# Regrouping the gate table's one-hot and PSUM slots: two slots of eight tokens in place of four slots of four

A Trainium2 kernel in raw Bass, reviewed for correctness before it was run.

## The reference

~~~python
import jax, jax.numpy as jnp
from jax import lax
import numpy as np
D_MODEL = 2048
BATCH = 1
SEQ = 512
DEPTH = 1
N_META = 16
RMS_EPS = 1e-6
HEAD_DIM = 128
ATT_Q_HEADS = 8
ATT_KV_HEADS = 2
ATT_GROUP = ATT_Q_HEADS // ATT_KV_HEADS
WINDOW = 128
ATT_BLOCK = 128
ROPE_THETA = 500000.0
ROPE_DIM = HEAD_DIM // 4
HGRN_HEADS = 8
HGRN_DK = 128
HGRN_DV = 128
HGRN_CHUNK = 64
ATT_WIDTH = ATT_Q_HEADS * HEAD_DIM
HGRN_WIDTH = HGRN_HEADS * HGRN_DV
MIX_WIDTH = ATT_WIDTH + HGRN_WIDTH
Q_COLS = ATT_Q_HEADS * HEAD_DIM
KV_COLS = ATT_KV_HEADS * HEAD_DIM
HK = HGRN_HEADS * HGRN_DK
HV = HGRN_HEADS * HGRN_DV
IN_SPLITS = [Q_COLS, KV_COLS, KV_COLS, HK, HK, HV, HV]
IN_COLS = sum(IN_SPLITS)
PEER_HEADS = 8
PEER_NKEYS = 128
PEER_N = PEER_NKEYS * PEER_NKEYS
PEER_DKEY = 256
PEER_DHALF = PEER_DKEY // 2
PEER_TOPK = 16
PEER_TOKEN_BLOCK = 128
kernel_name = "hymba_swa_sink_hgrn2_peer_block"
def rms_norm(x, g):
    xf = x.astype(jnp.float32)
    y = xf * lax.rsqrt(jnp.mean(xf * xf, axis=-1, keepdims=True) + RMS_EPS)
    return (y * g.astype(jnp.float32)).astype(x.dtype)
def partial_rope(x, pos):
    half = ROPE_DIM // 2
    inv = ROPE_THETA ** (-jnp.arange(0, ROPE_DIM, 2, dtype=jnp.float32) / ROPE_DIM)
    ang = pos.astype(jnp.float32)[:, None] * inv[None, :]
    cos = jnp.cos(ang)[None, :, None, :]
    sin = jnp.sin(ang)[None, :, None, :]
    xr = x[..., :ROPE_DIM].astype(jnp.float32)
    x1, x2 = xr[..., :half], xr[..., half:]
    rot = jnp.concatenate([x1 * cos - x2 * sin, x2 * cos + x1 * sin], axis=-1)
    return jnp.concatenate([rot.astype(x.dtype), x[..., ROPE_DIM:]], axis=-1)
def sliding_window_sink_attention(q, k, v, sinks):
    B, L = q.shape[0], q.shape[1]
    pad = ATT_BLOCK - N_META
    Lp = L + pad
    nb = Lp // ATT_BLOCK
    padw = ((0, 0), (pad, 0), (0, 0), (0, 0))
    qb = jnp.pad(q, padw).reshape(B, nb, ATT_BLOCK, ATT_KV_HEADS, ATT_GROUP, HEAD_DIM)
    kb = jnp.pad(k, padw).reshape(B, nb, ATT_BLOCK, ATT_KV_HEADS, HEAD_DIM)
    vb = jnp.pad(v, padw).reshape(B, nb, ATT_BLOCK, ATT_KV_HEADS, HEAD_DIM)
    def with_meta_and_band(t, tb):
        prev = jnp.concatenate([jnp.zeros_like(tb[:, :1]), tb[:, :-1]], axis=1)
        meta = jnp.broadcast_to(t[:, None, :N_META], (B, nb, N_META, ATT_KV_HEADS, HEAD_DIM))
        return jnp.concatenate([meta, prev, tb], axis=2)
    keys = with_meta_and_band(k, kb)
    vals = with_meta_and_band(v, vb)
    qpos = (jnp.arange(Lp) - pad).reshape(nb, ATT_BLOCK)
    kpos = jnp.concatenate([qpos - ATT_BLOCK, qpos], axis=-1)
    rel = qpos[:, :, None] - kpos[:, None, :]
    band_mask = (rel >= 0) & (rel < WINDOW) & (kpos[:, None, :] >= N_META)
    meta_mask = jnp.arange(N_META)[None, None, :] <= qpos[:, :, None]
    mask = jnp.concatenate([meta_mask, band_mask], axis=-1)
    scale = HEAD_DIM ** -0.5
    scores = jnp.einsum('bnqhgd,bnkhd->bhgnqk', qb, keys).astype(jnp.float32) * scale
    scores = jnp.where(mask, scores, -jnp.inf)
    sink = jnp.broadcast_to(sinks.astype(jnp.float32).reshape(1, ATT_KV_HEADS, ATT_GROUP, 1, 1, 1),
                            scores.shape[:-1] + (1,))
    probs = jax.nn.softmax(jnp.concatenate([scores, sink], axis=-1), axis=-1)[..., :-1]
    out = jnp.einsum('bhgnqk,bnkhd->bnqhgd', probs.astype(v.dtype), vals)
    return out.reshape(B, Lp, ATT_WIDTH)[:, pad:]
def _hgrn2_chunk_step(state, inp):
    q, lf, kk, v = inp
    C = q.shape[2]
    b = jnp.cumsum(lf, axis=2)
    causal = jnp.tril(jnp.ones((C, C), dtype=bool))
    diff = b[:, :, :, None, :] - b[:, :, None, :, :]
    decay = jnp.exp(jnp.where(causal[None, None, :, :, None], diff, -jnp.inf))
    scores = jnp.einsum('bhtsk,bhsk->bhts', q[:, :, :, None, :] * decay, kk)
    o = (jnp.einsum('bhts,bhsv->bhtv', scores, v)
         + jnp.einsum('bhtk,bhkv->bhtv', q * jnp.exp(b), state))
    b_last = b[:, :, -1:, :]
    new_state = (jnp.exp(b_last[:, :, 0, :])[..., None] * state
                 + jnp.einsum('bhsk,bhsv->bhkv', kk * jnp.exp(b_last - b), v))
    return new_state, o
def hgrn2_mixer(hq, hf, hi, hg, lb, norm_g):
    B, L = hq.shape[0], hq.shape[1]
    out_dtype = hi.dtype
    lbf = lb.astype(jnp.float32)
    z = hf.astype(jnp.float32)
    logf = jnp.log(lbf + (1.0 - lbf) * jax.nn.sigmoid(z))
    kgate = (1.0 - lbf) * jax.nn.sigmoid(-z)
    q = jax.nn.silu(hq.astype(jnp.float32))
    v = hi.astype(jnp.float32)
    pad = HGRN_CHUNK - N_META
    Lp = L + pad
    nc = Lp // HGRN_CHUNK
    def chunks(t, d):
        t = jnp.pad(t, ((0, 0), (pad, 0), (0, 0)))
        return t.reshape(B, nc, HGRN_CHUNK, HGRN_HEADS, d).transpose(1, 0, 3, 2, 4)
    xs = (chunks(q, HGRN_DK), chunks(logf, HGRN_DK), chunks(kgate, HGRN_DK), chunks(v, HGRN_DV))
    s0 = jnp.zeros((B, HGRN_HEADS, HGRN_DK, HGRN_DV), jnp.float32)
    _, o = lax.scan(_hgrn2_chunk_step, s0, xs)
    o = o.transpose(1, 0, 3, 2, 4).reshape(B, Lp, HGRN_HEADS, HGRN_DV)[:, pad:]
    o = rms_norm(o, norm_g.reshape(HGRN_HEADS, HGRN_DV)).reshape(B, L, HV)
    return (o * jax.nn.silu(hg.astype(jnp.float32))).astype(out_dtype)
def peer_ffn(x, w_q, sub_keys, u, v):
    B, S, D = x.shape
    T = B * S
    xt = x.reshape(T, D)
    q = (xt @ w_q).reshape(T, PEER_HEADS, 2, PEER_DHALF)
    s = jnp.einsum('thcd,hcnd->thcn', q, sub_keys).astype(jnp.float32)
    s1v, s1i = lax.top_k(s[:, :, 0], PEER_TOPK)
    s2v, s2i = lax.top_k(s[:, :, 1], PEER_TOPK)
    cand = (s1v[..., :, None] + s2v[..., None, :]).reshape(T, PEER_HEADS, PEER_TOPK * PEER_TOPK)
    cidx = (s1i[..., :, None] * PEER_NKEYS + s2i[..., None, :]).reshape(T, PEER_HEADS, PEER_TOPK * PEER_TOPK)
    top_s, top_pos = lax.top_k(cand, PEER_TOPK)
    eidx = jnp.take_along_axis(cidx, top_pos, axis=-1)
    gates = jax.nn.softmax(top_s, axis=-1)
    nblk = T // PEER_TOKEN_BLOCK
    xb = xt.reshape(nblk, PEER_TOKEN_BLOCK, D)
    eb = eidx.reshape(nblk, PEER_TOKEN_BLOCK, PEER_HEADS * PEER_TOPK)
    gb = gates.reshape(nblk, PEER_TOKEN_BLOCK, PEER_HEADS * PEER_TOPK)
    def block(args):
        xs, es, gs = args
        a = jnp.einsum('td,ted->te', xs, u[es])
        hact = (jax.nn.gelu(a.astype(jnp.float32)) * gs).astype(xs.dtype)
        return jnp.einsum('te,ted->td', hact, v[es])
    out = lax.map(block, (xb, eb, gb))
    return out.reshape(B, S, D)
def setup_inputs(seed: int = 0) -> dict:
    key = jax.random.key(seed)
    ks = jax.random.split(key, 16)
    f32 = jnp.float32
    def nrm(k, shape, scale):
        return jax.random.normal(k, shape, f32) * scale
    return {
        "x": nrm(ks[0], (BATCH, SEQ, D_MODEL), 1.0),
        "meta_tokens": nrm(ks[1], (N_META, D_MODEL), 1.0),
        "hgrn_lb_logits": nrm(ks[2], (DEPTH + 1, HK), 0.5),
        "ln_mix_g": 1.0 + nrm(ks[3], (DEPTH, D_MODEL), 0.02),
        "w_in": nrm(ks[4], (DEPTH, D_MODEL, IN_COLS), D_MODEL ** -0.5),
        "q_norm_g": 1.0 + nrm(ks[5], (DEPTH, HEAD_DIM), 0.02),
        "k_norm_g": 1.0 + nrm(ks[6], (DEPTH, HEAD_DIM), 0.02),
        "attn_sinks": nrm(ks[7], (DEPTH, ATT_Q_HEADS), 0.5),
        "hgrn_norm_g": 1.0 + nrm(ks[8], (DEPTH, HV), 0.02),
        "w_out": nrm(ks[9], (DEPTH, MIX_WIDTH, D_MODEL), MIX_WIDTH ** -0.5),
        "ln_ffn_g": 1.0 + nrm(ks[10], (DEPTH, D_MODEL), 0.02),
        "peer_w_q": nrm(ks[11], (DEPTH, D_MODEL, PEER_HEADS * PEER_DKEY), D_MODEL ** -0.5),
        "peer_sub_keys": nrm(ks[12], (DEPTH, PEER_HEADS, 2, PEER_NKEYS, PEER_DHALF), PEER_DHALF ** -0.5),
        "peer_u": nrm(ks[13], (DEPTH, PEER_N, D_MODEL), D_MODEL ** -0.5),
        "peer_v": nrm(ks[14], (DEPTH, PEER_N, D_MODEL), 0.25),
    }
def reference(x, meta_tokens, hgrn_lb_logits, ln_mix_g, w_in, q_norm_g, k_norm_g, attn_sinks,
              hgrn_norm_g, w_out, ln_ffn_g, peer_w_q, peer_sub_keys, peer_u, peer_v):
    B, S, D = x.shape
    meta = jnp.broadcast_to(meta_tokens[None].astype(x.dtype), (B, N_META, D))
    h = jnp.concatenate([meta, x], axis=1)
    L = S + N_META
    pos = jnp.arange(L)
    lbs = jnp.cumsum(jax.nn.softmax(hgrn_lb_logits.astype(jnp.float32), axis=0), axis=0)
    split_at = list(np.cumsum(IN_SPLITS)[:-1])
    for l in range(DEPTH):
        hn = rms_norm(h, ln_mix_g[l])
        proj = hn @ w_in[l]
        aq, ak, av, hq, hf, hi, hg = jnp.split(proj, split_at, axis=-1)
        aq = partial_rope(rms_norm(aq.reshape(B, L, ATT_Q_HEADS, HEAD_DIM), q_norm_g[l]), pos)
        ak = partial_rope(rms_norm(ak.reshape(B, L, ATT_KV_HEADS, HEAD_DIM), k_norm_g[l]), pos)
        av = av.reshape(B, L, ATT_KV_HEADS, HEAD_DIM)
        att = sliding_window_sink_attention(aq, ak, av, attn_sinks[l])
        rec = hgrn2_mixer(hq, hf, hi, hg, lbs[l], hgrn_norm_g[l])
        h = h + jnp.concatenate([att, rec], axis=-1) @ w_out[l]
        if l == DEPTH - 1:
            h = h[:, N_META:]
        h = h + peer_ffn(rms_norm(h, ln_ffn_g[l]), peer_w_q[l], peer_sub_keys[l], peer_u[l], peer_v[l])
    return h
_drawn_inputs = setup_inputs
def setup_inputs(seed=0):
    import zlib
    import numpy as np
    out = dict(_drawn_inputs(seed))
    spreads = {}
    factors = {'ln_mix_g': 3.263,
     'q_norm_g': 8.0,
     'k_norm_g': 8.0,
     'attn_sinks': 8.0,
     'hgrn_norm_g': 13.053,
     'ln_ffn_g': 26.136}
    for name, (base, spread) in spreads.items():
        noise = np.random.default_rng([zlib.crc32(name.encode()), seed]).standard_normal(out[name].shape)
        drawn = base * np.exp(spread * noise) if base else spread * noise
        out[name] = __import__('jax').numpy.asarray(drawn.astype(out[name].dtype))
    for name, factor in factors.items():
        out[name] = (out[name] * factor).astype(out[name].dtype)
    return out
~~~

## The kernel before

This version passed the check below.

Parts that the change does not touch are left out, as marked.

~~~python
import itertools
from contextlib import ExitStack
import numpy as np
import concourse.bass as bass
from concourse import mybir
ALU = mybir.AluOpType
ACT = mybir.ActivationFunctionType
AX = mybir.AxisListType
F32 = mybir.dt.float32
F32R = mybir.dt.float32r
U32 = mybir.dt.uint32
U8 = mybir.dt.uint8
P = 128
D = 2048
DC = D // P
T = 512
TB = T // P
M = 16
L = M + T
HD = 128
QH, KVH = 8, 2
GROUP = QH // KVH
RH = 8
ROPE = 32
HALF = ROPE // 2
EPS = 1e-6
SCALE = HD ** -0.5
BAND = 2 * P
KEYS = M + BAND
NEG = -1e30
LEVELS = 7
PH, NK, TOPK = 8, 128, 16
PC = 512
KB = 1024
DENSE_TB = 3
TD = DENSE_TB * P
BASE = 16512
# ... lines 38 to 67 left out
def norm_rows(nc, tag, tiles, scaled_tiles, meta, gain, parts, columns, ident, place, kb, stream,
# ... lines 69 to 72 left out
    with ExitStack() as ctx:
        def sem(name):
            used.append(ctx.enter_context(nc.semaphore(f"{tag}_{name}")))
# ... lines 76 to 86 left out
        banks = [ctx.enter_context(nc.psum_tensor(f"{tag}_bank{b}", [P, TB, P], F32)) for b in range(NORM_BANKS)]
        meta_bank = ctx.enter_context(nc.psum_tensor(f"{tag}_meta_bank", [P, DC, M], F32))
# ... lines 89 to 190 left out
NORM_BANKS = 6
SPAN = 2
STEPS = DC // SPAN
QSPAN, QSTEPS = 2 * SPAN, STEPS // 2
RAW = 4
class Stream:
    def __init__(self, nc, tag, place, kb, src, span=SPAN, parts_kb=None):
# ... lines 198 to 203 left out
        self.loaded = [nc.alloc_semaphore(f"{tag}_loaded{i}") for i in range(RAW)]
        self.high, self.low, self.used = (nc.alloc_semaphore(f"{tag}_{name}")
# ... lines 206 to 258 left out
META_PIECES, PLAIN_PIECES, TURNED_PIECES = 3, 4, 4
NAT_PIECES = META_PIECES + PLAIN_PIECES
PIECES = NAT_PIECES + TURNED_PIECES
ORDER = [2, 7, 8, 0, 1, 9, 10, 3, 4, 5, 6]
GATE_PIECE = PIECES - 2
META_LAG = GATE_PIECE - META_PIECES - 1
KV_PIECE, HI_PIECE, Q_PIECE, HG_PIECE = 0, 1, 3, 5
def project(nc, place, kb, stream, hn, nat, nat_meta, meta_row, turned, cst, spent):
# ... lines 267 to 269 left out
    with ExitStack() as ctx:
        def sem(name):
            used.append(ctx.enter_context(nc.semaphore(f"proj_{name}")))
# ... lines 273 to 276 left out
        banks = [ctx.enter_context(nc.psum_tensor(f"proj_bank{b}", [P, PC], F32)) for b in range(4)]
        meta_bank = ctx.enter_context(nc.psum_tensor("proj_meta", [P, PC], F32))
        turn_bank = ctx.enter_context(nc.psum_tensor("proj_turn", [P, 4, M], F32))
# ... lines 280 to 532 left out
HEAD_HALVES = slice(0, RH // 2), slice(RH // 2, RH)
def attend(nc, place, kb, nat, nat_meta, turned_rows, keys, logs, mix, cst, load_keep, keep_in, spent):
    pairs = GROUP * TB // 2
    qk = GROUP + 1
    with ExitStack() as ctx:
        def sem(name):
            return ctx.enter_context(nc.semaphore(f"att_{name}"))
# ... lines 540 to 558 left out
        s_bank = [ctx.enter_context(nc.psum_tensor(f"att_s{b}", [P, 2, PC], F32)) for b in range(2)]
        t_bank = ctx.enter_context(nc.psum_tensor("att_t", [P, 2, PC], F32))
        o_bank = [ctx.enter_context(nc.psum_tensor(f"att_o{b}", [P, 2, HD], F32)) for b in range(2)]
# ... lines 562 to 746 left out
GRAM_BANKS = 3
GRAM_AHEAD, OUT_AHEAD, HALF_AHEAD = 2, 2, 2
def recur(nc, place, kb, spare_kb, nat, nat_meta, turned, keys, logs, mix, cst, stream, stat):
    grams = LEVELS + 1
    with ExitStack() as ctx:
        def sem(name):
            return ctx.enter_context(nc.semaphore(f"rec_{name}"))
        def bank(name, shape):
            return ctx.enter_context(nc.psum_tensor(f"rec_{name}", shape, F32))
        gaps = place("rec_gaps", [P, 2, T], F32, kb + 33)
        decays = place("rec_decays", [P, 2, T], F32, kb + 37)
        halves = place("rec_halves", [P, 2, T], F32, kb + 41)
# ... lines 759 to 801 left out
        def _(pool):
            def head(h, hb):
                b_real = logs[:, h, M:L]
                def gap(l):
                    m = P >> (l + 1)
                    b, d = split(b_real, l), split(gaps[:, turn(hb, l), :], l)
                    edge = b[:, :, 0, m - 1:m].to_broadcast([P, T // (2 * m), m])
                    pool.wait_ge(decay_ready, h * LEVELS + (l + 1))
# ... lines 810 to 823 left out
        def _(act):
# ... lines 825 to 835 left out
            def head(h, hb):
# ... lines 837 to 846 left out
                for l in range(LEVELS):
                    b = turn(hb, l)
                    act.wait_ge(gap_ready, h * LEVELS + (l + 1))
                    act.wait_ge(half_ready, h * LEVELS + (l + 1))
                    act.activation(decays[:, b, :], gaps[:, b, :], ACT.Exp)\
                        .then_inc(decay_ready, 1)
                    if l == 1:
# ... lines 854 to 979 left out
OUT_PIECES = D // PC
AHEAD = DC // 2
TURN_AFTER = {1: (8, 10), 2: (10, 13), 3: (13, 16)}
def mix_out(nc, place, stream, mix, mixT, h, x, cst, sums, next_stream, nat, stat):
    hi, lo = mixT
    with ExitStack() as ctx:
        def sem(name):
            return ctx.enter_context(nc.semaphore(f"out_{name}"))
# ... lines 988 to 992 left out
        t_bank = [ctx.enter_context(nc.psum_tensor(f"out_t{b}", [P, TB, P], F32)) for b in range(4)]
        banks = [ctx.enter_context(nc.psum_tensor(f"out_bank{b}", [P, PC], F32)) for b in range(4)]
# ... lines 995 to 1105 left out
HC = 2 * PH
WIDE, NARROW = 4, 4
CANDS = WIDE * TOPK + (TOPK - WIDE) * NARROW
HEAD_LINKS = 4 + 1 + 4 + 5 + 1
def route(nc, place, kb, stream, xT, picks, cst, plain_stored):
    with ExitStack() as ctx:
        def sem(name):
            return ctx.enter_context(nc.semaphore(f"route_{name}"))
        qT = place("route_qT", [P, 2, T], F32, kb)
        sc = place("route_scores", [P, 4, TB, NK], F32, kb + 4)
        rest = place("route_rest", [P, 2, TB, NK], F32, kb + 12)
        cand = place("route_cand", [P, TB, CANDS], F32, kb + 16)
        cand_rest = place("route_cand_rest", [P, TB, CANDS], F32, kb + 18)
# ... lines 1119 to 1121 left out
        idx_f = place("route_idx_f", [P, 2, 2, TB, TOPK], F32, kb + 37)
        best = place("route_best", [P, TB, TOPK], F32, kb + 38)
        pos = place("route_pos", [P, 4, TB, TOPK], U32, kb + 38.25)
        quarterf = place("route_quarterf", [P, 4, TB, TOPK], F32, kb + 39.25)
        pos_f = place("route_pos_f", [P, 2, TB, TOPK], F32, kb + 40.25)
        total = place("route_total", [P, 2, TB, PH], F32, kb + 40.75)
        q_done, q_out, s_done, s_out = sem("q_done"), sem("q_out"), sem("s_done"), sem("s_out")
        chain, scores_used, shifted, exp_done = (sem("chain"), sem("scores_used"), sem("shifted"),
                                                 sem("exp_done"))
        places_met, hot_done, waited = sem("places_met"), sem("hot_done"), sem("waited")
        q_bank = [[ctx.enter_context(nc.psum_tensor(f"route_q{s}{k}", [P, T], F32))
                   for k in range(2)] for s in range(2)]
        s_bank = [[ctx.enter_context(nc.psum_tensor(f"route_s{s}{k}", [P, TB, NK], F32))
                   for k in range(2)] for s in range(2)]
        block = ctx.enter_context(nc.Block())
        def each_head(eng, head, peeled):
            for m in range(peeled):
                head(m, m % 2, True)
            with eng.Fori(peeled // 2, PH // 2) as i:
                for s in range(2):
                    head(i * 2 + s, s, False)
        @block.sync
        def _(sp):
            stream.load_rest(sp, PH)
        @block.gpsimd
        def _(pool):
            def weigh(m, s):
                pool.wait_ge(places_met, m - 1)
                for c in range(2):
                    last = pool.tensor_tensor(
                        hot[:, s, c], hot[:, s, c],
                        idx_f[:, s, c].unsqueeze(2).to_broadcast([P, TB, TOPK, TOPK]), ALU.mult)
                last.then_inc(hot_done, 1)
            def head(m, s, first):
                for g in range(QSTEPS):
                    if not (first and m == 0 and g < 2):
                        stream.split_low(pool, m, g)
                    if g == 1 and not first:
                        weigh(m, s)
            each_head(pool, head, 2)
            weigh(PH, 0)
            weigh(PH + 1, 1)
        @block.tensor
        def _(pe):
            stream.start_free(pe)
            def scores(m, s, wait_bank=True):
                for k in range(2):
                    pe.wait_ge(q_out, m * 2 + (k - 1))
                    if wait_bank:
                        pe.wait_ge(s_out, m * 2 + (k - 5))
                    for tb in range(TB):
                        last = pe.matmul(s_bank[s][k][:, tb, :], qT[:, k, tb * P:(tb + 1) * P],
                                         cst["sub_keys"][:, m * 2 + (k - 2), :],
                                         start=True, stop=True)
                    last.then_inc(s_done, 1)
            def head(m, s, first):
                for g in range(QSTEPS):
                    stream.await_step(pe, m, g)
                    for at in range(QSPAN):
                        c = g * QSPAN + at
                        for k in range(2):
                            if c == 0 and not (first and m < 2):
                                pe.wait_ge(q_out, m * 2 + (k - 3))
                            w = [part[:, k * P:(k + 1) * P] for part in stream.parts(g, at)]
                            last = product(pe, q_bank[s][k][:, :].rearrange("p (b t) -> p b t", t=P), w, [x[:, :, c, :] for x in xT],
                                           c == 0, c == DC - 1)
                            if c == DC - 1 and k == 0:
                                last.then_inc(q_done, 1)
                    stream.release(last)
                    if g == 0 and not (first and m == 0):
                        scores(m, 1 - s, not (first and m < 3))
            each_head(pe, head, 4)
            scores(PH, 1)
        @block.scalar
        def _(act):
            def empty_scores(m, s, wait_place=True):
                for k in range(2):
                    act.wait_ge(s_done, m * 2 + (k - 1))
                    if wait_place and k == 0:
                        act.wait_ge(scores_used, m - 2)
                    act.copy(sc[:, 2 * s + k], s_bank[s][k][:, :, :]).then_inc(s_out, 1)
            def head(m, s, first, last=False):
                if not (first and m == 0):
                    stream.split_high(act, m, 1)
                stream.split_high(act, m, 2)
                if not (first and m == 0):
                    empty_scores(m, 1 - s, not (first and m < 3))
                stream.split_high(act, m, 3)
                if not last:
                    stream.split_high(act, m + 1, 0)
                act.wait_ge(q_done, m + 1)
                if not (first and m == 0):
                    act.wait_ge(s_done, m * 2)
                act.copy(qT[:, 0, :], q_bank[s][0][:, :]).then_inc(q_out, 1)
                stream.await_piece(act, m)
                act.copy(qT[:, 1, :], q_bank[s][1][:, :]).then_inc(q_out, 1)
            for m in range(4):
                head(m, m % 2, True)
            with act.Fori(2, PH // 2 - 1) as i:
                for s in range(2):
                    head(i * 2 + s, s, False)
            head(PH - 2, 0, False)
            head(PH - 1, 1, False, True)
            empty_scores(PH, 1)
            act.wait_ge(shifted, 1)
            act.activation(picks[2][:, :, :], picks[2][:, :, :], ACT.Exp).then_inc(exp_done, 1)
        @block.vector
        def _(dve):
            count = Count(dve, chain)
            link = count.link
            def take_wait():
                dve.sem_inc(waited, 1)
            def top16(rows, rests, values, places):
                take_wait()
                for part in range(2):
                    cols = slice(8 * part, 8 * part + 8)
                    src = rows if part == 0 else rests
                    for r, v in zip(src, values):
                        last = dve.max(out=v[:, cols], in_=r)
                    link(last)
                    take_wait()
                    for r, v, p in zip(src, values, places):
                        last = dve.max_index(out=p[:, cols], in_max=v[:, cols], in_values=r)
                    if part == 0:
                        for r, t, v in zip(rows, rests, values):
                            last = dve.match_replace(out=t, in_to_replace=v[:, cols],
                                                     in_values=r, imm_value=-3.0e38)
                    link(last)
                    take_wait()
            def keep(m, s):
                dve.wait_ge(hot_done, m)
                for c in range(2):
                    last = dve.tensor_reduce(picks[c][:, :, pl(m * TOPK - TOPK, TOPK)], hot[:, s, c],
                                             AX.X, ALU.add)
                link(last)
            def head(m, s, first):
                dve.wait_ge(s_out, m * 2 + 2)
                both = [(c, tb) for c in range(2) for tb in range(TB)]
                top16([sc[:, 2 * s + c, tb, :] for c, tb in both],
                      [rest[:, c, tb, :] for c, tb in both],
                      [val[:, c, tb, :] for c, tb in both], [idx[:, c, tb, :] for c, tb in both])
                dve.sem_inc(scores_used, 1)
                dve.tensor_copy(idx_f[:, s], idx[:, :, :, :])
                for ranks, width, at in ((slice(0, WIDE), TOPK, 0),
                                         (slice(WIDE, TOPK), NARROW, WIDE * TOPK)):
                    rows = ranks.stop - ranks.start
                    last = dve.tensor_tensor(
                        cand[:, :, at:at + rows * width].rearrange("p b (i j) -> p b i j", j=width),
                        val[:, 0, :, ranks].unsqueeze(3).to_broadcast([P, TB, rows, width]),
                        val[:, 1, :, 0:width].unsqueeze(2).to_broadcast([P, TB, rows, width]),
                        ALU.add)
                link(last)
                tiles = range(TB)
                top16([cand[:, b, :] for b in tiles], [cand_rest[:, b, :] for b in tiles],
                      [best[:, b, :] for b in tiles], [pos[:, 0, b, :] for b in tiles])
                dve.tensor_copy(picks[2][:, :, pl(m * TOPK, TOPK)], best[:, :, :])
                dve.tensor_scalar(pos[:, 1], pos[:, 0], 4, None, ALU.logical_shift_right)
                dve.tensor_scalar(pos[:, 2], pos[:, 0], 2, None, ALU.logical_shift_right)
                dve.tensor_scalar(pos[:, 3], pos[:, 0], NARROW - 1, None, ALU.bitwise_and)
                link(dve.tensor_scalar(pos[:, 0], pos[:, 0], TOPK - NARROW, None, ALU.bitwise_and))
                link(dve.tensor_copy(quarterf[:, :, :, :], pos[:, :, :, :]))
                link(dve.scalar_tensor_tensor(pos_f[:, 0], quarterf[:, 2], -(WIDE * TOPK // NARROW - WIDE),
                                              quarterf[:, 1], ALU.add, ALU.max))
                link(dve.scalar_tensor_tensor(pos_f[:, 1], pos_f[:, 0], WIDE - 0.5, quarterf[:, 0],
                                              ALU.is_lt, ALU.mult))
                link(dve.tensor_tensor(pos_f[:, 1], pos_f[:, 1], quarterf[:, 3], ALU.add))
                if not (first and m == 0):
                    keep(m, 1 - s)
                for c in range(2):
                    last = dve.tensor_tensor(
                        hot[:, s, c].rearrange("p b n r -> p (b n) r"),
                        pos_f[:, c].rearrange("p b n -> p (b n)").unsqueeze(2)
                        .to_broadcast([P, TB * TOPK, TOPK]),
                        cst["iota"][:, 0:TOPK].unsqueeze(1).to_broadcast([P, TB * TOPK, TOPK]),
                        ALU.is_equal)
                last.then_inc(places_met, 1)
            dve.wait_ge(plain_stored, 16)
            head(0, 0, True)
            head(1, 1, True)
            with dve.Fori(1, PH // 2) as i:
                count.enter(i - 1, 2 * HEAD_LINKS)
                for s in range(2):
                    head(i * 2 + s, s, False)
                count.leave(PH // 2 - 1)
            gates = picks[2][:, :, :].rearrange("p b (h n) -> p b h n", n=TOPK)
            tops = total[:, 0]
            link(dve.tensor_copy(tops, gates[:, :, :, 0]))
            dve.tensor_tensor(gates, gates, tops.unsqueeze(3).to_broadcast([P, TB, PH, TOPK]),
                              ALU.subtract).then_inc(shifted, 1)
            keep(PH, 1)
            dve.wait_ge(exp_done, 1)
            link(dve.tensor_reduce(total[:, 1], gates, AX.X, ALU.add))
            link(dve.reciprocal(total[:, 1], total[:, 1]))
            dve.tensor_tensor(gates, gates, total[:, 1].unsqueeze(3)
                              .to_broadcast([P, TB, PH, TOPK]), ALU.mult)
SLOTS, SLOT_TOKENS = 4, 4
TABLE_TOKENS = 64
PARTS = TD // TABLE_TOKENS
def gate_table(nc, place, stages, stored, hot, picks, picksT, table, cst, at_turned, sparse):
    run = SLOTS * SLOT_TOKENS
    slots_of_part = TABLE_TOKENS // SLOT_TOKENS
    with ExitStack() as ctx:
        def sem(name):
            return ctx.enter_context(nc.semaphore(f"table_{name}"))
        turned, turned_out = sem("turned"), sem("turned_out")
        gated, picks_kept = sem("gated"), sem("picks_kept")
        banks_done, banks_out = sem("banks_done"), sem("banks_out")
        apart, matched = sem("apart"), sem("matched")
        minus = place("table_minus", [P, TD + SLOTS * SLOT_TOKENS], F32, 206)
        gaps = place("table_gaps", [P, 2, SLOT_TOKENS, NK], F32, 88)
        t_bank = [ctx.enter_context(nc.psum_tensor(f"table_t{b}", [P, TB, P], F32)) for b in range(3)]
        banks = [ctx.enter_context(nc.psum_tensor(f"table_b{b}", [P, SLOT_TOKENS, NK], F32))
                 for b in range(SLOTS)]
        block = ctx.enter_context(nc.Block())
        @block.sync
        def _(sp):
            sp.wait_ge(turned, 3)
            sp.wait_ge(picks_kept, 2)
            at_turned(sp)
            with sp.Fori(0, PARTS // 2) as q:
                for s in range(2):
                    sp.wait_ge(banks_out, q * (2 * slots_of_part) + (slots_of_part * (s + 1) + SLOTS))
                    sp.dma_start(table[q * 2 + s], stages[s][:]).then_inc(stored[s], 16)
        @block.tensor
        def _(pe):
            pe.sem_inc(banks_done, SLOTS)
            for k in range(3):
                for tb in range(TB):
                    last = pe.transpose(t_bank[k][:, tb, :], picks[k][:, tb, :], cst["ident"][:, :])
                last.then_inc(turned, 1)
            with pe.Fori(0, TD // run) as i:
                for s in range(SLOTS):
                    pe.wait_ge(gated, i * SLOTS + (s + 1))
                    if s % 2:
                        pe.wait_ge(matched, i * (SLOTS // 2) + (s // 2 + 1))
                    pe.wait_ge(banks_out, i * SLOTS + (s + 1))
                    for j in range(SLOT_TOKENS):
                        last = pe.matmul(banks[s][:, j, :], hot[:, s, 1, j, :], hot[:, s, 0, j, :],
                                         start=True, stop=True)
                    last.then_inc(banks_done, 1)
        @block.vector
        def _(dve):
            last = TB - 1
            dve.scalar_tensor_tensor(sparse["experts"][:, :], picks[0][:, last, :], float(NK),
                                     picks[1][:, last, :], ALU.mult, ALU.add).then_inc(picks_kept, 1)
            dve.tensor_copy(sparse["gates"][:, :], picks[2][:, last, :]).then_inc(picks_kept, 1)
            for k in range(3):
                dve.wait_ge(turned, k + 1)
                dve.tensor_copy(picksT[:, k, :], t_bank[k][:, :, :].rearrange("p b t -> p (b t)"))\
                    .then_inc(turned_out, 1)
            dve.wait_ge(turned_out, 3)
            dve.tensor_scalar(minus[:, :], picksT[:, 0, 0:TD + run], -1.0, None, ALU.mult).then_inc(apart, 1)
            with dve.Fori(0, TD // run) as i:
                for s in range(SLOTS):
                    dve.wait_ge(banks_done, i * SLOTS + (s + 1))
                    start = i * run + s * SLOT_TOKENS
                    if s % 2 == 0:
                        dve.tensor_tensor(hot[:, s, 0],
                                          cst["iota"][:, :].unsqueeze(1).to_broadcast([P, SLOT_TOKENS, NK]),
                                          picksT[:, 0, pl(start, SLOT_TOKENS)].unsqueeze(2)
                                          .to_broadcast([P, SLOT_TOKENS, NK]), ALU.is_equal)
                    for j in range(SLOT_TOKENS):
                        gated_hot = dve.tensor_scalar(hot[:, s, 1, j, :], cst["iota"][:, :],
                                                      picksT[:, 1, pl(start + j, 1)],
                                                      picksT[:, 2, pl(start + j, 1)],
                                                      ALU.is_equal, ALU.mult)
                    gated_hot.then_inc(gated, 1)
        @block.scalar
        def _(act):
            act.sem_inc(banks_out, SLOTS)
            def match(s, start, count):
                gap = gaps[:, s // 2]
                for j in range(SLOT_TOKENS):
                    last = act.activation(gap[:, j, :], cst["iota"][:, :], ACT.Square,
                                          bias=minus[:, pl(start + s * SLOT_TOKENS + j, 1)])
                last.then_inc(apart, 1)
                act.wait_ge(apart, count + 1)
                act.activation(hot[:, s, 0], gap[:, :, :], ACT.Relu, bias=1.0, scale=-1.0)\
                    .then_inc(matched, 1)
            act.wait_ge(apart, 1)
            for s in range(1, SLOTS, 2):
                match(s, 0, s // 2 + 1)
            for q in range(PARTS):
                if q >= 2:
                    act.wait_ge(stored[q % 2], 16 * (q // 2))
                with act.Fori(0, TABLE_TOKENS // run) as i:
                    for s in range(SLOTS):
                        act.wait_ge(banks_done, i * SLOTS + (slots_of_part * q + s + SLOTS + 1))
                        act.copy(stages[q % 2][:, :, pl(i * run + s * SLOT_TOKENS, SLOT_TOKENS)],
                                 banks[s][:, :, :].rearrange("p t i -> p i t"))\
                            .then_inc(banks_out, 1)
                        if s % 2:
                            rounds = TABLE_TOKENS // run * q + 1
                            match(s, i * run + rounds * run, i * 2 + (2 * rounds + s // 2 + 1))
HALF_D = D // 2
KEYS_OF_MACRO = 4
MACROS = NK // KEYS_OF_MACRO
STEPS_OF_MACRO = 8
CHUNKS = 2 * STEPS_OF_MACRO
TASKS = 2 * STEPS_OF_MACRO
FIRST_MIX = MACROS // 2
RAW_SLOTS, ROW_SLOTS, NOW = 4, 4, 4
SPLITS = (("v", 0), ("u", 2), ("u", 3), ("v", 1), ("u", 4), ("v", 2), ("v", 3), ("u", 5))
def experts(nc, place, h, xT, raw, loaded, loads, table, table_stored, out, sparse):
    xh, xl = xT
    load_u, load_v = loads
    with ExitStack() as ctx:
        def sem(name):
            return ctx.enter_context(nc.semaphore(f"exp_{name}"))
        uh = place("exp_uh", [P, 2, DC, P], F32R, 32)
        ul = place("exp_ul", [P, 2, DC, P], F32R, 48)
        vh = place("exp_vh", [P, 2, KEYS_OF_MACRO, PC], F32R, 128)
        vl = place("exp_vl", [P, 2, KEYS_OF_MACRO, PC], F32R, 144)
        ah = place("exp_ah", [P, KEYS_OF_MACRO, TD], F32R, 160)
        al = place("exp_al", [P, KEYS_OF_MACRO, TD], F32R, 166)
        gates = place("exp_gates", [P, 2, TD], F32, 192)
        act_f = place("exp_act", [P, 2, TD], F32, 195)
        rows = [place(f"exp_rows{s}", [P, HALF_D], F32, kb) for s, kb in enumerate((88, 92, 172, 200))]
        dots = place("exp_dots", [P, 2, P], F32, 199)
        weights = place("exp_weights", [P, P], F32, 204)
        now = place("exp_now", [P, 2, NOW], U32, 204.5)
        gates_in = [sem(f"gates_in{b}") for b in range(2)]
        high, low = sem("high"), sem("low")
        a_done, gelu_done, weighted, a_high, a_split = (sem("a_done"), sem("gelu_done"),
                                                        sem("weighted"), sem("a_high"), sem("a_split"))
        o_done, o_out, stored = sem("o_done"), sem("o_out"), sem("stored")
        now_ready, waited, task_done = sem("now_ready"), sem("waited"), sem("task_done")
        rows_in = [sem(f"rows_in{s}") for s in range(ROW_SLOTS)]
        dots_summed, dots_open, weights_ready = sem("dots_summed"), sem("dots_open"), sem("weights_ready")
        a_bank = [ctx.enter_context(nc.psum_tensor(f"exp_a{b}", [P, T], F32)) for b in range(2)]
        o_bank = [ctx.enter_context(nc.psum_tensor(f"exp_o{b}", [P, PC], F32)) for b in range(2 * DENSE_TB)]
        block = ctx.enter_context(nc.Block())
        units = DENSE_TB * (D // PC)
        def wait(eng, s, value):
            if not isinstance(value, int) or value > 0:
                eng.wait_ge(s, value)
        def is_last(m):
            return isinstance(m, int) and m == MACROS - 1
        def split_of(m, step):
            kind, which = SPLITS[step]
            return None if kind == "u" and which >= KEYS_OF_MACRO and is_last(m) else (kind, which)
        def chunk_of(m, step, half):
            return 2 * step + half - (2 if is_last(m) and step > KEYS_OF_MACRO else 0)
        def run(eng, macro, between=None):
            macro(0, "dot")
            with eng.Fori(1, FIRST_MIX) as m:
                macro(m, "dot")
            if between:
                between()
            with eng.Fori(FIRST_MIX, MACROS - 1) as m:
                macro(m, "mix")
            macro(MACROS - 1, "mix")
        def pick(m, kind, t):
            return m * (TASKS // 2) + (t // 2 - (P if kind == "mix" else 0))
        def part(tile, kind, which, half):
            if kind == "u":
                return tile[:, which % 2, half * (DC // 2):(half + 1) * (DC // 2), :]\
                    .rearrange("p c e -> p (c e)")
            return tile[:, which % 2, 2 * half:2 * half + 2, :].rearrange("p k d -> p (k d)")
        @block.sync
        def _(sp):
            def macro(m, kind):
                for step, half in itertools.product(range(STEPS_OF_MACRO), range(2)):
                    split = split_of(m, step)
                    if split is not None:
                        c = chunk_of(m, step, half)
                        sp.wait_ge(low, m * CHUNKS + (c + 1))
                        kind_of, which = split
                        if kind_of == "u":
                            load_u(sp, m * KEYS_OF_MACRO + which, half, c % RAW_SLOTS)
                        else:
                            load_v(sp, m, which, half, c % RAW_SLOTS)
                    if half == 0 and 1 <= step <= KEYS_OF_MACRO:
                        key = step - 1
                        wait(sp, weighted, m * KEYS_OF_MACRO + (key - 1))
                        sp.dma_start(gates[:, key % 2, :].rearrange("p (q t) -> p q t", q=PARTS),
                                     table[:, :, m * KEYS_OF_MACRO + key, :].rearrange("q j t -> j q t"))\
                            .then_inc(gates_in[key % 2], 16)
            for s in table_stored:
                sp.wait_ge(s, 16 * PARTS // 2)
            run(sp, macro)
            columns = out.rearrange("(b p) d -> p b d", p=P)
            for dc in range(D // PC):
                cols = slice(dc * PC, (dc + 1) * PC)
                sp.wait_ge(o_out, (MACROS - 1) * units + DENSE_TB * (dc + 1))
                sp.dma_start(columns[:, 0:DENSE_TB, cols], h[:, 0:DENSE_TB, cols]).then_inc(stored, 16)
            sp.wait_ge(task_done, MACROS * TASKS)
            sp.dma_start(out[TD:T, :], h[:, TB - 1, :]).then_inc(stored, 16)
            sp.wait_ge(stored, 16 * (D // PC + 1))
        @block.gpsimd
        def _(pool):
            def macro(m, kind):
                for t in range(TASKS):
                    slot, turn, place_now = t % ROW_SLOTS, t // (2 * NOW), t // 2 % NOW
                    if t % (2 * NOW) == 0:
                        pool.tensor_copy(now[:, turn, :],
                                         sparse["experts"][:, pl(pick(m, kind, t), NOW)]).then_inc(now_ready, 1)
                        pool.wait_ge(now_ready, m * 2 + (turn + 1))
                    wait(pool, task_done, m * TASKS + (t - ROW_SLOTS + 1))
                    pool.sem_inc(waited, 1)
                    pool.indirect_dma_start(
                        rows[slot][:, :], None, sparse["u" if kind == "dot" else "v"],
                        bass.IndirectOffsetOnAxis(ap=now[:, turn, place_now:place_now + 1], axis=0),
                        element_offset=t % 2 * (NK * NK * HALF_D)).then_inc(rows_in[slot], 16)
            run(pool, macro)
        @block.tensor
# ... lines 1528 to 1701 left out
def build(nc, a, out):
# ... lines 1703 to 1722 left out
    plain_table = nc.dram_tensor("plain_rows_table", [P, D], F32, kind="Internal").ap()
    w_q = Stream(nc, "w_q", place, 32, a["w_q"], QSPAN)
    picks = [place(f"picks{k}", [P, TB, P], F32, 182 + 2 * k) for k in range(3)]
    picksT = place("picksT", [P, 3, T], F32, 200)
    stages = [place(f"table_stage{i}", [P, NK, TABLE_TOKENS], F32, kb) for i, kb in enumerate((32, 128))]
    hot = place("table_hot", [P, SLOTS, 2, SLOT_TOKENS, NK], F32, 160)
    raw = place("exp_raw", [P, RAW_SLOTS, HALF_D], F32, 176)
    raw_in = [nc.alloc_semaphore(f"exp_raw_in{n}") for n in range(RAW_SLOTS)]
    sub_keys = place("sub_keys", [P, HC, NK], F32, 128)
    table = nc.dram_tensor("gate_table", [PARTS, NK, NK, TABLE_TOKENS], F32, kind="Internal").ap()
    sparse = {
# ... lines 1734 to 1736 left out
        "x_in": nc.alloc_semaphore("sparse_x_in"),
# ... lines 1738 to 1740 left out
    gain_in, plain_ready, plain_stored = (nc.alloc_semaphore(name) for name in
# ... lines 1742 to 1757 left out
    early_in, late_in = nc.alloc_semaphore("early_consts"), nc.alloc_semaphore("late_consts")
    keep_in = nc.alloc_semaphore("keep_in")
    keys_loaded = nc.alloc_semaphore("sub_keys_loaded")
# ... lines 1761 to 1811 left out
    stored = [nc.alloc_semaphore(f"table_stored{i}") for i in range(2)]
    gate_table(nc, place, stages, stored, hot, picks, picksT, table, cst, load_first_experts, sparse)
    experts(nc, place, h, xT, raw, raw_in, (load_u, load_v), table, stored, out, sparse)
CONSTANTS = [
# ... lines 1816 to 1822 left out
ROWS = ("iota", "qk_gain", "sinks", "keep", "hgrn_gain")
def turn_rows(w, pieces, cols):
    return w.reshape(DC, P, pieces, cols).transpose(2, 1, 0, 3)
def kernel(**inputs):
# ... lines 1827 to 1831 left out
    arrays = {
# ... lines 1833 to 1846 left out
        "w_q": turn_rows(i["peer_w_q"][0], PH, 2 * P),
        "sub_keys": i["peer_sub_keys"][0].reshape(HC, NK, P).transpose(2, 0, 1),
        "u": i["peer_u"][0].reshape(NK, NK, DC, P).transpose(0, 3, 2, 1).reshape(NK, P, D),
        "u_rows": i["peer_u"][0].reshape(NK * NK, 2, HALF_D).transpose(1, 0, 2),
        "v": i["peer_v"][0].reshape(MACROS, 2, 2, NK, D // PC, PC).transpose(0, 4, 1, 3, 2, 5)
        .reshape(MACROS, D // PC, 2, NK, 2 * PC),
        "v_rows": i["peer_v"][0].reshape(NK * NK, 2, HALF_D).transpose(1, 0, 2),
    }
    arrays = {f"in_{name}": np.ascontiguousarray(value) for name, value in arrays.items()}
    nc = bacc.Bacc("TRN2", target_bir_lowering=False, num_devices=1)
    aps = {name[3:]: nc.dram_tensor(name, value.shape, mybir.dt.from_np(value.dtype),
                                    kind="ExternalInput").ap() for name, value in arrays.items()}
    out = nc.dram_tensor("out_dram", [T, D], F32, kind="ExternalOutput").ap()
# ... lines 1860 to 1863 left out
~~~

## The change

The gate-table stage builds each token's gate matrix from one-hot operands, with slots of tokens rotating between the Vector, Scalar and Tensor engines. The change keeps sixteen tokens per round but groups them as two slots of eight tokens, so each PSUM slot covers two banks. Scalar evacuations, Square/Relu matches and semaphore handshakes then come half as often and each moves twice the data. The gap buffer takes its leading size from `SLOTS // 2`, because only odd slots are matched on the Scalar engine.

~~~diff
--- before.py
+++ after.py
@@ -1313,9 +1313,9 @@
             link(dve.tensor_reduce(total[:, 1], gates, AX.X, ALU.add))
             link(dve.reciprocal(total[:, 1], total[:, 1]))
             dve.tensor_tensor(gates, gates, total[:, 1].unsqueeze(3)
                               .to_broadcast([P, TB, PH, TOPK]), ALU.mult)
-SLOTS, SLOT_TOKENS = 4, 4
+SLOTS, SLOT_TOKENS = 2, 8
 TABLE_TOKENS = 64
 PARTS = TD // TABLE_TOKENS
 def gate_table(nc, place, stages, stored, hot, picks, picksT, table, cst, at_turned, sparse):
     run = SLOTS * SLOT_TOKENS
@@ -1327,9 +1327,9 @@
         gated, picks_kept = sem("gated"), sem("picks_kept")
         banks_done, banks_out = sem("banks_done"), sem("banks_out")
         apart, matched = sem("apart"), sem("matched")
         minus = place("table_minus", [P, TD + SLOTS * SLOT_TOKENS], F32, 206)
-        gaps = place("table_gaps", [P, 2, SLOT_TOKENS, NK], F32, 88)
+        gaps = place("table_gaps", [P, SLOTS // 2, SLOT_TOKENS, NK], F32, 88)
         t_bank = [ctx.enter_context(nc.psum_tensor(f"table_t{b}", [P, TB, P], F32)) for b in range(3)]
         banks = [ctx.enter_context(nc.psum_tensor(f"table_b{b}", [P, SLOT_TOKENS, NK], F32))
                  for b in range(SLOTS)]
         block = ctx.enter_context(nc.Block())
~~~

## The check

The check is the build for the chip, then a run in the instruction-level simulator with its race detector on. The run must end, and the outputs must be finite and agree with the reference within bounds. The ways it can end:

A. it passes
B. a data race: two accesses to the same memory (SBUF, PSUM or DRAM) that nothing orders, a PSUM bank conflict among them
C. a semaphore race: a wait that different increments can meet, or an increment or clear that is not ordered with a wait and can change what the wait sees
D. deadlock or hang: instructions wait on each other for ever, whether the build finds the cycle, the simulator stops, or the run times out
E. NaN or inf turns up in an output or on the way
F. wrong values: finite, but they differ from the reference by more than the check allows
G. a read of memory that was never written or still holds another tile's data, or an access out of bounds
H. the build refuses the kernel: no space, an operand or instruction that the hardware rules do not allow, or a check of the builder such as low-precision accumulation
I. the chip stops the program with an error

## The review, before the run

**Sizes.** `run = SLOTS * SLOT_TOKENS` stays 16, and TD // run = 24 rounds. `slots_of_part` falls from 16 to 8.
- `hot` is [P,2,2,8,128] F32 = 16 KiB, the same bytes at 160..176.
- `gaps` is [P,1,8,128] = 4 KiB at 88, as before. `s // 2` is 0 for the only odd slot, so the index is in bounds.
- `minus` is unchanged at TD + 16 columns. The furthest prefetch starts at 384 and reads up to column 399, which is in bounds.

**PSUM.** Three `t_bank` tensors take one 2 KiB bank each. Two `banks` tensors of 4 KiB take two banks each, so seven of eight are used. Each matmul writes 128 columns; j = 0..3 fall in one bank and j = 4..7 in the next, so no matmul crosses a bank. Two-bank tensors already exist (`att_s`, [P,2,PC]). The evacuation copy reads two banks in one instruction, which the Trainium skill's "Advanced Engine Details and Errata" allows.

**banks_done / banks_out.** Let n = SLOTS·i + s.
- PE waits `banks_out >= n+1` with a seed of SLOTS, so copy n-2 is done. Safe.
- DVE waits `banks_done >= n+1`, so matmul n-2 is done before `hot[:, s]` is rewritten. Safe.
- ACT waits `i*SLOTS + slots_of_part*q + s + SLOTS + 1`, so matmul n is done. Safe.
- SP waits 16q + 8(s+1) + 2, which is the seed plus whole parts. Safe.
- All of these follow the constants.

**gated / matched on PE.** `gated` rises once per slot and the wait is i·2+s+1. `matched` is waited as `i * (SLOTS // 2) + (s // 2 + 1)` = i+1, one match per round. Correct.

**gaps and hot[:,1,0] reuse.** The next Squares follow ACT's wait on slot 1's `banks_done`. PE issued those matmuls only after `matched`, so the earlier Relu has finished and the old `hot` has been read. No race.

**apart, the least trusted place.** DVE raises it once, on `minus`. Each `match` raises it once on its last Square, then does `act.wait_ge(apart, count + 1)`. So `count` must be the running number of matches.
- The prologue runs `for s in range(1, SLOTS, 2)`, now only s = 1: `match(1, 0, 1)`. `apart` goes 1 → 2 and the wait is for 2. It passes.
- The loop passes `i * 2 + (2 * rounds + s // 2 + 1)`. The literal 2s are the old matches per round, SLOTS // 2 at SLOTS = 4. The diff leaves them alone.
- At q = 0, i = 0: `rounds` = 1, s = 1, so count = 0 + 2 + 0 + 1 = 3 and ACT waits for `apart >= 4`.
- Increments so far: DVE 1, prologue 1, this match's Squares 1, total 3. Nothing else can raise `apart`, because DVE's one increment is spent and ACT is the engine waiting.

With four slots the same place worked: 1 + 2 + 1 = 4 against a wait for 4. With two slots, one match per round, the right count is i + rounds + 1 = 2, a wait for 3.

**What follows.** ACT stops in its first table round, after the copies of slots 0 and 1. `matched` stays at 1, so PE can finish slot 0 of round 1 and then waits for 2. DVE fills round 1's slots, starts slot 0 of round 2, then stops at slot 1 waiting on `banks_done`. `banks_out` stays at 4 while SP needs 10 for the first store. No engine can move.

**Order of failure.** The first round's accesses are ordered as shown, so no race comes before the stop. No bad value can reach the output, because it is never written. Operand shapes look acceptable, so a build refusal is unlikely unless the build itself finds the wait that can never be met, which counts as the same fault.

Chances: A 2%, B 2%, C 1%, D 91%, E 0%, F 1%, G 1%, H 2%, I 0%.

Forecast: D

## The result

The version deadlocked.

~~~text
DeadlockException: Deadlock detected!
simulate(): machine quiescent with 6 timeline(s) still parked — deadlock:
  core 0 I-13217: parked on SemWait { wait: SyncWait { sync_type: semaphore, id: 239, ant_name: Some("table_banks_out"), wait_mode: sem_ge_reg, wait_value: None, wait_reg: Some("SP_tmp_8457") }, receive_overhead_ns: 0 }
  core 0 I-13230: parked on SemWait { wait: SyncWait { sync_type: semaphore, id: 238, ant_name: Some("table_banks_done"), wait_mode: sem_ge_reg, wait_value: None, wait_reg: Some("DVE_tmp_8663") }, receive_overhead_ns: 11 }
  core 0 I-8519: parked on SemWait { wait: SyncWait { sync_type: semaphore, id: 241, ant_name: Some("table_matched"), wait_mode: sem_ge_reg, wait_value: None, wait_reg: Some("PE_tmp_8516") }, receive_overhead_ns: 12 }
  core 0 I-8870: parked on SemWait { wait: SyncWait { sync_type: semaphore, id: 240, ant_name: Some("table_apart"), wait_mode: sem_ge_reg, wait_value: None, wait_reg: Some("Activation_tmp_8803") }, receive_overhead_ns: 8 }
  core 0 I-8871: parked on DeviceAcquire { device: Engine { engine: Activation, component: WAIT_STAGE }, role: OTHER, parts: DeviceParts { mask: 65535, mode: 0 } }
  core 0 I-9325: parked on SemWait { wait: SyncWait { sync_type: semaphore, id: 96, ant_name: Some("barrier_Pool_Activation_PE_DVE_SP_gather"), wait_mode: sem_ge_imm, wait_value: Some(4), wait_reg: None }, receive_overhead_ns: 8 }
  Core 0: ACT waits for an instruction of its own.
  The program has branches, so an instruction said to be still to come may never run.
  Core 0: ACT is stuck at I-8870 (Activation, kernel.py:1399): table_apart (Sem240) is 3 and must be >= 4. ACT I-8868 (Activation, kernel.py:1395) adds 1 on each pass of its loop, and ACT is stuck in that loop at I-8870; 5 more instructions would add to it.
  Core 0: PE is stuck at I-8519 (EventSemaphore, just before kernel.py:1359): table_matched (Sem241) is 1 and must be >= 2. ACT I-8870 (Activation, kernel.py:1399) would add 1, but ACT is stuck at it; 5 more instructions would add to it.
  Core 0: DVE is stuck at I-13230 (FusedRegOps, just before kernel.py:1384): table_banks_done (Sem238) is 5 and must be >= 6. PE I-8512 (Matmult, kernel.py:1359) adds 1 on each pass of its loop, and PE is stuck in that loop at I-8519; 1 more instruction would add to it.
  Core 0: PL is stuck at I-9325 (EventSemaphore, just before kernel.py:1517): barrier_Pool_Activation_PE_DVE_SP_gather (Sem96) is 0 and must be >= 4. SP I-9322 (Drain) would add 1, but comes 8 instructions after I-13217, where SP is stuck; 7 more instructions would add to it.
[cut]
~~~

## The repair

A later version passed the same check. Against the failing version:

~~~diff
--- before.py
+++ after.py
@@ -1406,19 +1406,19 @@
                     act.wait_ge(stored[q % 2], 16 * (q // 2))
                 with act.Fori(0, TABLE_TOKENS // run) as i:
                     for s in range(SLOTS):
                         act.wait_ge(banks_done, i * SLOTS + (slots_of_part * q + s + SLOTS + 1))
                         act.copy(stages[q % 2][:, :, pl(i * run + s * SLOT_TOKENS, SLOT_TOKENS)],
                                  banks[s][:, :, :].rearrange("p t i -> p i t"))\
                             .then_inc(banks_out, 1)
                         if s % 2:
                             rounds = TABLE_TOKENS // run * q + 1
-                            match(s, i * run + rounds * run, i * 2 + (2 * rounds + s // 2 + 1))
+                            match(s, i * run + rounds * run, i * (SLOTS // 2) + (SLOTS // 2 * rounds + s // 2 + 1))
 HALF_D = D // 2
 KEYS_OF_MACRO = 4
 MACROS = NK // KEYS_OF_MACRO
 STEPS_OF_MACRO = 8
 CHUNKS = 2 * STEPS_OF_MACRO
 TASKS = 2 * STEPS_OF_MACRO
 FIRST_MIX = MACROS // 2
 RAW_SLOTS, ROW_SLOTS, NOW = 4, 4, 4
 SPLITS = (("v", 0), ("u", 2), ("u", 3), ("v", 1), ("u", 4), ("v", 2), ("v", 3), ("u", 5))
~~~

## Why

**The fault.** The change sets `SLOTS, SLOT_TOKENS = 2, 8`. One expression on the Scalar engine still counts matches as if there were four slots:

`match(s, i * run + rounds * run, i * 2 + (2 * rounds + s // 2 + 1))`

Only odd slots are matched, so a round has `SLOTS // 2` matches. That is two with four slots and one with two. The literals in `i * 2` and `2 * rounds` kept the old value.

**The arithmetic.** `table_apart` is raised once by the Vector engine for `minus`, and once by the last Square of each `match`. The match then does `act.wait_ge(apart, count + 1)`, so `count` must be the running number of matches.

- The prologue is `match(1, 0, 1)`. The semaphore goes from 1 to 2 and the wait is for 2, so it passes.
- In the loop at q = 0, i = 0, `rounds` is 1 and s is 1. The passed count is 0 + 2 + 0 + 1 = 3, so the wait is for 4.
- The increments by then are 1 + 1 + 1 = 3. The tool prints "table_apart (Sem240) is 3 and must be >= 4".

With the old four slots the same place had 1 + 2 + 1 = 4, which met the wait.

**Who waits for whom.** On ACT the order in `match` is the last Square (I-8868), then the wait, then the Relu that raises `matched` (I-8870). The wait is parked on I-8870. Any further Square that raises `apart` lies in a later trip or in the loop of a later q, behind I-8870, and the Vector engine's single increment is spent. ACT therefore waits for an instruction of its own, as the tool says.

The other engines follow from that.
- PE needs `matched` >= 2 for slot 1 of i = 1. It has 1, from the prologue. The missing increment is on the parked Relu.
- PE finished three slots on top of the seed of 2, so `table_banks_done` is 5. DVE at slot 1 of i = 2 needs 2·2 + 1 + 1 = 6. The missing increment is on the matmuls behind PE's parked wait.
- SP waits on `table_banks_out` for its first store. By count it needs 10 while only the seed of 2 and two copies have arrived. The printed part of the log does not show this value.
- Pool waits at a barrier that is 0 and must reach 4. SP's later drain, behind its parked wait, would add one of the increments.

**The repair.** Its single changed line passes `i * (SLOTS // 2) + (SLOTS // 2 * rounds + s // 2 + 1)`. With two slots that is i + rounds + 1. Before the loop's match at (q, i) there has been 1 prologue match and 4q + i loop matches, which is i + rounds in all. This match is therefore number i + rounds + 1, and `apart` stands at exactly `count + 1`. This holds for all 24 loop matches.

It is a cure: each Relu still waits for its own Squares, neither earlier nor later. At four slots the new expression equals the old one. The repair has no other lines, and the rest of the regrouping (banks, `hot`, `gaps`, the other counts) stayed as it was and passed.

**Not settled.** The log does not explain its "5 more instructions would add to it". The number fits the code: `for q in range(PARTS)` is a Python loop with PARTS = 6, so five more copies of the `match` follow the one that is stuck. Nothing shown says whether the two-slot grouping is faster than the four-slot one.

## On a chip

The fault would also hang a chip: by the code, ACT waits for a semaphore value that only its own later instructions could supply, and PE, DVE and SP wait behind it. The Trainium skill's "Debugging Trainium Hangs" lists unsatisfiable semaphore waits as a cause of kernel hangs, which end in the execution timeout; this was not run on a chip.

## The review in hindsight

The forecast was right. The deciding step was to treat `count` as the running number of matches and evaluate it on the first loop trip: "count = 0 + 2 + 0 + 1 = 3 and ACT waits for `apart >= 4`", against "total 3". Checking the same place at four slots, "1 + 2 + 1 = 4 against a wait for 4", showed that the literals encode the old slot count.

The knock-on account also agrees with the log. `matched` stays at 1 with PE waiting for 2, and DVE stops at slot 1 of round 2 on `banks_done`. The statement that `banks_out` stays at 4 is sound by count, but the printed part of the log does not show the value.

No real flaw is visible in the steps the run tests.

## What to carry to other kernels

When a slot count changes, look for literals in semaphore arithmetic that equal a quantity derived from it, such as matches per round. Here the counts written with `SLOTS` and `slots_of_part` followed the change, and the one written with a bare 2 for the matches per round did not. For each counted wait, add up the increments that can have happened on the first loop trip and compare them with the wait value. A wait that is still short of its value, and whose only remaining increments lie behind it on the same engine, can never be met.
